# A change to a kernel

A Trainium2 kernel in Tile for eight cores. Each change is traced through the code before it is run; then its result is given, and at the end why.

## The inputs

From the reference program:

~~~python
D_MODEL = 1024
BATCH = 1
SEQ = 256
DEPTH = 2
D_FF = 2816
CHUNK = 128
A_GROUPS = 4
A_GROUP_CH = 128
A_HALF = A_GROUPS * A_GROUP_CH
N_HEADS = 8
HEAD_DIM = 64
ATT_W = N_HEADS * HEAD_DIM
IDX_HEADS = 8
IDX_DIM = 64
TOPK_MAX = 256
Q_BLOCK = 128
ROPE_THETA = 10000.0
EPS = 1e-6
SPLIT_SIZES = (A_HALF, A_HALF, ATT_W, ATT_W, ATT_W, IDX_HEADS * IDX_DIM, IDX_DIM, IDX_HEADS, D_MODEL, D_MODEL)
SPLIT_POINTS = tuple(int(v) for v in np.cumsum(SPLIT_SIZES)[:-1])
N_IN = int(sum(SPLIT_SIZES))
kernel_name = "hybrid_gmlp_dsa_macaron"
_drawn_inputs = setup_float32
def setup_float32(seed: int = 0) -> dict:
    key = jax.random.key(0)
    ks = jax.random.split(key, 20)
    f32 = jnp.float32
    def nrm(k, shape, scale):
        return jax.random.normal(k, shape, f32) * scale
    def gain(k, shape):
        return 1.0 + 0.05 * jax.random.normal(k, shape, f32)
    return {
        "x": jax.random.normal(ks[0], (BATCH, SEQ, D_MODEL), f32),
        "ffn1_norm": gain(ks[1], (DEPTH, D_MODEL)),
        "ffn1_w_gu": nrm(ks[2], (DEPTH, D_MODEL, 2 * D_FF), D_MODEL ** -0.5),
        "ffn1_w_down": nrm(ks[3], (DEPTH, D_FF, D_MODEL), D_FF ** -0.5),
        "mix_norm": gain(ks[4], (DEPTH, D_MODEL)),
        "w_in": nrm(ks[5], (DEPTH, D_MODEL, N_IN), D_MODEL ** -0.5),
        "b_gate": nrm(ks[6], (DEPTH, 2 * D_MODEL), 0.02),
        "gmlp_ln_g": gain(ks[7], (DEPTH, A_HALF)),
        "gmlp_ln_b": nrm(ks[8], (DEPTH, A_HALF), 0.02),
        "gmlp_w_s": nrm(ks[9], (DEPTH, A_GROUPS, CHUNK, CHUNK), 0.5 * CHUNK ** -0.5),
        "gmlp_b_s": 1.0 + 0.1 * jax.random.normal(ks[10], (DEPTH, A_GROUPS, CHUNK), f32),
        "w_pa": nrm(ks[11], (DEPTH, A_HALF, D_MODEL), A_HALF ** -0.5),
        "w_pb": nrm(ks[12], (DEPTH, ATT_W, D_MODEL), ATT_W ** -0.5),
        "w_out": nrm(ks[13], (DEPTH, D_MODEL, D_MODEL), D_MODEL ** -0.5),
        "ffn2_norm": gain(ks[14], (DEPTH, D_MODEL)),
        "ffn2_w_gu": nrm(ks[15], (DEPTH, D_MODEL, 2 * D_FF), D_MODEL ** -0.5),
        "ffn2_w_down": nrm(ks[16], (DEPTH, D_FF, D_MODEL), D_FF ** -0.5),
        "final_norm": gain(ks[17], (D_MODEL,)),
    }
def setup_float32(seed=0):
    import zlib
    import numpy as np
    out = dict(_drawn_inputs(seed))
    spreads = {}
    factors = {'b_gate': 8.0, 'gmlp_ln_g': 5.261, 'gmlp_ln_b': 8.0}
    for name, (base, spread) in spreads.items():
        noise = np.random.default_rng([zlib.crc32(name.encode()), seed]).standard_normal(out[name].shape)
        drawn = base * np.exp(spread * noise) if base else spread * noise
        out[name] = __import__('jax').numpy.asarray(drawn.astype(out[name].dtype))
    for name, factor in factors.items():
        out[name] = (out[name] * factor).astype(out[name].dtype)
    return out
def setup_inputs():
    return {k: jnp.asarray(v).astype(jnp.bfloat16) for k, v in setup_float32(0).items()}
~~~

## The kernel

This version passes the check below.

~~~python
from contextlib import ExitStack
import numpy as np
import ml_dtypes
from concourse import bass, mybir
BF = mybir.dt.bfloat16
F32 = mybir.dt.float32
AF = mybir.ActivationFunctionType
OP = mybir.AluOpType
AX = mybir.AxisListType
ALL = [list(range(8))]
C8 = ("core_a", "core_b", "hbm")
C4 = ("core_a", "core_b")
D, T, L, FF = 1024, 256, 2, 2816
FS = FF // 8
NEG = -1.0e30
SENT = -3.0e38
EPS = 1e-6
ATT = 64 ** -0.5
MT = [(0, 128), (128, 128), (256, 96)]
GC = 0.7978845608028654
GK = 0.044715
def input_shard_spec():
    return {
        "mix_norm": (None, C8),
        "ffn2_norm": (None, C8),
        "final_norm": (C8,),
        "ffn1_w_down": (None, C8, None),
        "ffn2_w_down": (None, C8, None),
        "gmlp_ln_g": (None, C8),
        "gmlp_ln_b": (None, C8),
        "gmlp_w_s": (None, C4, None, None),
        "gmlp_b_s": (None, C4, None),
        "w_pa": (None, None, C8),
        "w_pb": (None, None, C8),
        "w_out": (None, None, C8),
    }
def _tables():
    bf = ml_dtypes.bfloat16
    p = np.arange(128)
    t = np.arange(T, dtype=np.float64)
    inv = 10000.0 ** (-(2.0 * (p % 32)) / 64.0)
    ang = inv[:, None] * t[None, :]
    cos = np.cos(ang)
    sin = np.sin(ang) * np.where((p % 64) < 32, -1.0, 1.0)[:, None]
    ident = np.eye(128)
    sel = np.zeros((128, 2, 8))
    for g in range(2):
        sel[p, g, g * 4 + p // 32] = 1.0
    cf = np.concatenate([cos, sin], axis=1).astype(np.float32)
    perm = np.zeros((128, 128))
    swap = (p // 64) * 64 + ((p % 64) + 32) % 64
    perm[swap, p] = 1.0
    delta = (p[:, None] % 32 == np.arange(32)[None, :]).astype(np.float64)
    tril = np.tril(np.ones((128, 128)))
    rep = np.zeros((128, 128))
    rep[p % 32, p] = 1.0
    ones = np.tile(np.array([[1.0 / D, 4.0 / D]]), (128, 1))
    cb = np.concatenate([ident, perm, delta, ones, tril, -rep, sel.reshape(128, 16)], axis=1).astype(bf)
    s = np.arange(T)
    cz = np.zeros((8, 32, T), bf)
    for r in range(8):
        tok = np.concatenate([c * 128 + r * 16 + np.arange(16) for c in range(2)])
        cz[r] = np.where(s[None, :] <= tok[:, None], 0.0, NEG).astype(bf)
    return cf, cb, cz
def kernel(tc, ins, outs):
    nc = tc.nc
    PE, DVE, ACT, POOL, SP = nc.tensor, nc.vector, nc.scalar, nc.gpsimd, nc.sync
    cf_np, cb_np, cz_np = _tables()
    cf_d = nc.inline_tensor(cf_np, name="cf_tab")
    cb_d = nc.inline_tensor(cb_np, name="cb_tab")
    cz_d = nc.inline_tensor(cz_np, name="cz_tab")
    out = outs[0]
    pid_sp = SP.partition_id()
    pid_p = POOL.partition_id()
    pid_v = DVE.partition_id()
    ET = mybir.EngineType
    with ExitStack() as es:
        P = es.enter_context(tc.sbuf_pool(name="persist", bufs=1))
        WP = es.enter_context(tc.sbuf_pool(name="wts", bufs=2))
        W2 = es.enter_context(tc.sbuf_pool(name="work", bufs=2))
        PS = es.enter_context(tc.psum_pool(name="ps", bufs=2))
        es.enter_context(tc.manual_schedule(engines={ET.PE, ET.DVE, ET.Activation, ET.Pool, ET.SP}))
        def dep(inst, on):
            tc.add_manual_dep(inst.ins, on.ins.name, mybir.DependencyInfo(
                mybir.DependencyClass.Sync, mybir.DependencyReason.DATA), reason="pace")
        queue = []
        key = [None]
        def enq(cost, o, i, **kw):
            queue.append((cost, o, i, kw, key[0]))
        def need(*k):
            while any(q[4] == k for q in queue):
                pump(.01)
        def pump(budget, after=None):
            while queue and budget > 0:
                c, o, i, kw, _ = queue.pop(0)
                q = SP.dma_start(o, i, **kw)
                if after is not None:
                    dep(q, after)
                budget -= c
        wgu, wd, mw = {}, {}, [{} for _ in range(L)]
        def plan_gu(f, l, parts=(0, 1), step=2):
            if (f, l) not in wgu:
                wgu[f, l] = WP.tile([128, 8, 2, FS], BF, name="wgu")
            t = wgu[f, l]
            key[0] = ("gu", f, l)
            src = ins[f"ffn{f}_w_gu"][l].rearrange("(k p) (g c) -> p k g c", p=128, g=2)
            for q in parts:
                for kh in range(0, 8, step):
                    enq(.275 * step, t[:, kh:kh + step, q, :], src[:, kh:kh + step, q, bass.ds(pid_sp * FS, FS)])
        def plan_d(f, l, parts=(0, 1, 2)):
            if (f, l) not in wd:
                wd[f, l] = WP.tile([128, 3, D], BF, name="wd")
            t = wd[f, l]
            key[0] = ("d", f, l)
            src = ins[f"ffn{f}_w_down"][l]
            for j in parts:
                o, m = MT[j]
                enq(0.75, t[0:m, j, :], src[o:o + m, :])
        def w1(l, nm, shape, dt=BF):
            t = WP.tile(shape, dt, name=nm, bufs=1)
            mw[l][nm] = t
            key[0] = (nm, l)
            return t
        def plan_qk1(l):
            wi = ins["w_in"][l].rearrange("(k p) n -> p k n", p=128)
            t = w1(l, "qk1", [128, 8, 128])
            enq(.75, t[:, :, 0:64], wi[:, :, bass.ds(pid_sp * 64 + 2560, 64)])
            enq(.75, t[:, :, 64:128], wi[:, :, 3072:3136])
        def plan_wi(l):
            wi = ins["w_in"][l].rearrange("(k p) n -> p k n", p=128)
            t = w1(l, "wi", [128, 8, 8])
            enq(.45, t[:], wi[:, :, 3136:3144])
        def plan_qk2(l):
            wi = ins["w_in"][l].rearrange("(k p) n -> p k n", p=128)
            t = w1(l, "qk2", [128, 8, 128])
            enq(.75, t[:, :, 0:64], wi[:, :, bass.ds(pid_sp * 64 + 1024, 64)])
            enq(.75, t[:, :, 64:128], wi[:, :, bass.ds(pid_sp * 64 + 1536, 64)])
        def plan_vvu(l):
            wi = ins["w_in"][l].rearrange("(k p) n -> p k n", p=128)
            t = w1(l, "vvu", [128, 8, 192])
            enq(.75, t[:, :, 0:64], wi[:, :, bass.ds(pid_sp * 64 + 512, 64)])
            enq(.75, t[:, :, 64:128], wi[:, :, bass.ds(pid_sp * 64, 64)])
            enq(.75, t[:, :, 128:192], wi[:, :, bass.ds(pid_sp * 64 + 2048, 64)])
        def plan_g(l):
            wi = ins["w_in"][l].rearrange("(k p) n -> p k n", p=128)
            t = w1(l, "g", [128, 8, 2, 128])
            for j in range(2):
                for k in range(0, 8, 4):
                    enq(.75, t[:, k:k + 4, j, :], wi[:, k:k + 4, bass.ds(pid_sp * 128 + 3144 + j * 1024, 128)])
        def plan_small(l, pid=None):
            pid = pid_sp if pid is None else pid
            t = w1(l, "ws", [128, 128])
            enq(.2, t[:], ins["gmlp_w_s"][l, 0])
            t = w1(l, "bs", [128, 1])
            enq(.06, t[:], ins["gmlp_b_s"][l].rearrange("o p -> p o"), allow_slow_non_contiguous=True)
            t = w1(l, "lng", [128, 2, 64])
            enq(.1, t[:, 0, :], ins["gmlp_ln_g"][l:l + 1, :].broadcast_to([128, 64]))
            enq(.1, t[:, 1, :], ins["gmlp_ln_b"][l:l + 1, :].broadcast_to([128, 64]))
            t = w1(l, "bg", [128, 2])
            enq(.06, t[:], ins["b_gate"][l].rearrange("(j c) -> c j", j=2)[bass.ds(pid * 128, 128), :], allow_slow_non_contiguous=True)
        def plan_mix3(l):
            pa = w1(l, "pa", [64, 8, 128])
            enq(.75, pa[:], ins["w_pa"][l].rearrange("(r p) n -> p r n", p=64))
            pb = w1(l, "pb", [64, 8, 128])
            enq(.75, pb[:], ins["w_pb"][l].rearrange("(r p) n -> p r n", p=64))
            wo = w1(l, "wo", [128, 8, 128])
            wos = ins["w_out"][l].rearrange("(r p) n -> p r n", p=128)
            for k in range(0, 8, 4):
                enq(.75, wo[:, k:k + 4], wos[:, k:k + 4])
        xin = P.tile([128, 2, D], BF, name="xin")
        cb = P.tile([128, cb_np.shape[1]], BF, name="cb")
        identb, permb = cb[:, 0:128], cb[:, 128:256]
        delta32, onesb, trilb, nrepb = cb[:, 256:288], cb[:, 288:290], cb[:, 290:418], cb[:, 418:546]
        sel = cb[:, 546:562].rearrange("p (g h) -> p g h", g=2)
        g0 = P.tile([8, 128], BF, name="g0")
        SP.dma_start(xin[:, 0, :], ins["x"][0, 0:128, :])
        SP.dma_start(cb[:, 0:128], cb_d[:, 0:128])
        SP.dma_start(g0[:], ins["ffn1_norm"][0].rearrange("(k p) -> k p", p=128))
        SP.dma_start(xin[:, 1, :], ins["x"][0, 128:256, :])
        SP.dma_start(cb[:, 128:562], cb_d[:, 128:562])
        plan_d(1, 0, (0,))
        pump(99)
        plan_gu(1, 0)
        pump(99)
        plan_d(1, 0, (1, 2))
        pump(99)
        xown = P.tile([128, 2, 128], BF, name="xown")
        SP.dma_start(xown[:], ins["x"][0].rearrange("(c p) f -> p c f", p=128)[:, :, bass.ds(pid_sp * 128, 128)])
        gains = P.tile([128, 7], BF, name="gains")
        cf = P.tile([128, cf_np.shape[1]], F32, name="cf")
        cosT, sinT = cf[:, 0:256], cf[:, 256:512]
        identf = P.tile([128, 128], F32, name="identf")
        czb = P.tile([32, T], BF, name="czb")
        plan_qk1(0)
        plan_wi(0)
        key[0] = None
        enq(.8, cf[:], cf_d[:, :])
        enq(.1, czb[:], cz_d[bass.ds(pid_sp, 1), :, :].rearrange("o p s -> (o p) s"))
        plan_qk2(0)
        pump(99)
        plan_vvu(0)
        warm_t = P.tile([128, 512], BF, name="warm")
        POOL.memset(warm_t[:], 0.0)
        warm_p = PS.tile([128, 512], F32, name="w", bufs=1)
        mhalf = P.tile([128, 2], F32, name="mhalf")
        qscale = P.tile([128, 1], F32, name="qscale")
        DVE.memset(qscale[0:64], -ATT)
        DVE.memset(qscale[64:128], 1.0)
        early_t = P.tile([1, 16], BF, name="early")
        DVE.tensor_copy(early_t[:], warm_t[0:1, bass.ds(pid_v * 16, 16)])
        DVE.memset(mhalf[:], -0.5)
        hids = [P.tile([128, 384], BF, name=f"hid{h}") for h in range(2)]
        for t in hids:
            POOL.memset(t[:, FS:384], 0.0)
        gainf = P.tile([128, 7], F32, name="gainf")
        gainh = P.tile([128, 7], F32, name="gainh")
        xT = P.tile([128, 2, 128], F32, name="xT")
        xTg = P.tile([128, 2, 128], F32, name="xTg")
        xgt = [P.tile([128, 8, 128], BF, name=f"xg{i}") for i in range(4)]
        NX = 6 * L
        ssg = [P.tile([128, 8, 1], F32, name=f"ssg{i}") for i in range(NX)]
        rst = [P.tile([128, 8, 128], BF, name=f"rs{i}") for i in range(4)]
        qx = P.tile([128, 8, 2, 16], BF, name="qx")
        qxa = P.tile([128, 8, 2, 16], BF, name="qxa")
        kag = P.tile([128, 8, T], BF, name="kag")
        vag = P.tile([128, 8, 128], BF, name="vag")
        lst = P.tile([128, 8, 4], F32, name="lst")
        uag = P.tile([64, 8, T], BF, name="uag")
        oag = [P.tile([64, 8, 4, 32], BF, name=f"oag{g}") for g in range(2)]
        zag = [P.tile([128, 8, 128], BF, name=f"zag{h}") for h in range(2)]
        shared = xgt + ssg + rst + [qx, qxa, kag, vag, lst, uag] + oag + zag
        nex = 2 * NX + 4 * L + L * 10
        cc = es.enter_context(tc.collective(
            replica_groups=ALL, sems=nex, shared_outs=[t[:] for t in shared]))
        sems = list(cc.sems)
        def bcast(dst, src, dst_tile, repeat=None, rearrange=None, sizes=None):
            s = sems.pop(0)
            inc = cc.remote_dma_broadcast_einops(dst, src, remote_sem=s, repeat=repeat, rearrange=rearrange, sizes=sizes)
            cc.wait_inc(s, inc, acquire=[dst_tile[:]])
        act = ACT.activation
        cnt = [0]
        def warm(n, cols=512, after=None):
            for _ in range(n):
                i = PE.matmul(warm_p[:, 0:cols], warm_t[:, 0:128], warm_t[:, 0:cols], start=True, stop=True)
                if after is not None:
                    dep(i, after)
        def publish(h, ps, half, gi, final=False):
            o = Src()
            o.n = cnt[0]
            cnt[0] += 1
            o.x = xgt[o.n % 4]
            gs = gainh if half else gainf
            coef = 0.5 if half else 1.0
            o.x4 = 0 if gi in (2, 3, 6) else 1
            xb = W2.tile([128, 128], BF, name="xb", bufs=3)
            o.xb = DVE.scalar_tensor_tensor(xb[:], ps[:], gs[:, gi:gi + 1], xTg[:, h, :], OP.mult, OP.add)
            if final:
                pt = PS.tile([128, 128], BF, name="c")
                PE.transpose(pt[:], xb[:], identb)
            else:
                bcast(o.x[:], xb[:], o.x, repeat="R p f -> S p R f")
            DVE.scalar_tensor_tensor(xT[:, h, :], ps[:], coef, xT[:, h, :], OP.mult, OP.add)
            o.sq = W2.tile([128, 128], BF, name="sq")
            act(o.sq[:], xT[:, h, :], AF.Square)
            if final:
                xb = W2.tile([128, 128], BF, name="xbT", bufs=2)
                DVE.tensor_copy(xb[:], pt[:])
                bcast(o.x[:], xb[:], o.x, repeat="R p f -> S p R f")
            return o
        def publish2(o):
            p1 = PS.tile([128, 1], F32, name="c")
            PE.matmul(p1[:], o.sq[:], onesb[:, o.x4:o.x4 + 1], start=True, stop=True)
            ss = W2.tile([128, 1], F32, name="ss", bufs=3)
            DVE.tensor_scalar(ss[:], p1[:], (4.0 if o.x4 else 1.0) * EPS / 8, None, OP.add)
            n = o.n
            bcast(ssg[n][:], ss[:], ssg[n], repeat="R p f -> S p R f")
            def ssq():
                v = W2.tile([128, 1], F32, name="v", bufs=3)
                DVE.tensor_reduce(v[:], ssg[n][:, :, 0], AX.X, OP.add)
                return v
            o.ssq = ssq
        def regain(gnext):
            act(xTg[:], xT[:], AF.Copy, scale=gainf[:, gnext:gnext + 1])
        class Src:
            pass
        def rstd(o):
            v = o.ssq()
            r = W2.tile([128, 1], F32, name="r", bufs=4)
            POOL.tensor_tensor(r[:], v[:], mhalf[:, 0:1], OP.pow)
            return r
        def rbc(r, dst):
            ps = PS.tile([128, 128], F32, name="c")
            PE.matmul(ps[:], r[:].broadcast_to([128, 128]), identf, start=True, stop=True)
            act(dst, ps[:], AF.Copy)
        def ffn(f, l, S, gi, ri, final=False, pump0=0, pump1=(0, 0, 0), first=None, post=lambda: None, post2=None):
            wg, w_d = wgu[f, l], wd[f, l]
            need("gu", f, l)
            st8 = [Src(), Src()]
            def dgr(h):
                o = st8[h]
                o.dg = W2.tile([128, 128], BF, name="dgr")
                DVE.tensor_scalar(o.dg[:], identb, o.r[:], o.r[:], OP.mult, OP.mult)
            def gmm(h):
                o = st8[h]
                o.pg = PS.tile([128, FS], F32, name="a")
                for k in range(8):
                    i = PE.matmul(o.pg[:], S[h].x[:, k, :], wg[:, k, 0, :], start=k == 0, stop=k == 7)
                    if k == 0:
                        first = i
                return first
            def umm(h, tag="b"):
                o = st8[h]
                o.pu = PS.tile([128, FS], F32, name=tag, bufs=1 if tag == "b" else 2)
                for k in range(8):
                    i = PE.matmul(o.pu[:], S[h].x[:, k, :], wg[:, k, 1, :], start=k == 0, stop=k == 7)
                return i
            def gate(h):
                o = st8[h]
                th = W2.tile([128, FS], BF, name="th")
                act(th[:], o.pg[:], AF.Tanh, scale=o.r[:])
                o.a = W2.tile([128, FS], F32, name="a")
                DVE.scalar_tensor_tensor(o.a[:], th[:], 1.0, o.pg[:], OP.add, OP.mult)
            def hid(h):
                o = st8[h]
                DVE.tensor_tensor(hids[h][:, 0:FS], o.pu[:], o.a[:], OP.mult)
            def tr(h, eng):
                o = st8[h]
                pt = PS.tile([128, 3, 128], F32, name="c")
                for j in range(3):
                    PE.matmul(pt[:, j, :], hids[h][:, j * 128:j * 128 + 128], o.dg[:], start=True, stop=True)
                o.hT = W2.tile([128, 3, 128], BF, name="hT")
                if eng is ACT:
                    act(o.hT[:], pt[:], AF.Copy)
                else:
                    DVE.tensor_copy(o.hT[:], pt[:])
            def down(h, q):
                o = st8[h]
                if q == 0:
                    o.st = W2.tile([128, 8, 128], BF, name="st")
                for fts, tag in (((0, 1, 2, 3), "d"),) if q == 0 else (((4, 5), "d"), ((6, 7), "c")):
                    pd = PS.tile([128, len(fts), 128], F32, name=tag)
                    for fi, ft in enumerate(fts):
                        for j, (c0, m) in enumerate(MT):
                            i = PE.matmul(pd[:, fi, :], w_d[0:m, j, ft * 128:ft * 128 + 128], o.hT[0:m, j, :], start=j == 0, stop=j == 2)
                    if tag == "c" or q == 0:
                        act(o.st[:, fts[0]:fts[-1] + 1, :], pd[:], AF.Copy)
                    else:
                        DVE.tensor_copy(o.st[:, fts[0]:fts[-1] + 1, :], pd[:])
                if q == 1:
                    rr = rst[(ri * 2 + h) % 4]
                    bcast(rr[:], o.st[:], rr, rearrange="R p S f -> S p R f")
                return i
            def summ(h):
                rr = rst[(ri * 2 + h) % 4]
                ps = PS.tile([128, 128], F32, name="c")
                for k in range(8):
                    i = PE.matmul(ps[:], identb, rr[:, k, :], start=k == 0, stop=k == 7)
                o = publish(h, ps, False, gi, final)
                o.last = i
                return o
            st8[0].r = rstd(S[0])
            i = gmm(0)
            if not first:
                publish2(S[1])
            pump(pump0, i)
            if first:
                st8[1].r = rstd(S[1])
                gmm(1)
                pool_loads()
                gate(0)
                dgr(0)
                umm(0)
                hid(0)
                gate(1)
                dgr(1)
                umm(1, "d")
                tr(0, ACT)
                first()
            else:
                umm(0)
                gate(0)
                dgr(0)
                st8[1].r = rstd(S[1])
                regain(gi)
                gmm(1)
                hid(0)
                tr(0, ACT)
                gate(1)
                umm(1)
                dgr(1)
            need("d", f, l)
            down(0, 0)
            hid(1)
            tr(1, DVE)
            down(0, 1)
            i = down(1, 0)
            pump(pump1[0], i)
            i = down(1, 1)
            pump(pump1[1], i)
            post()
            if not post2:
                warm(2)
            o0 = summ(0)
            if final:
                publish2(o0)
            pump(pump1[2], o0.last)
            warm(1)
            o1 = summ(1)
            if not final:
                publish2(o0)
            if post2:
                post2()
            return [o0, o1]
        def swap_w(l):
            m = mw[l]
            m["qk1s"] = WP.tile([128, 8, 128], BF, name="qk1s", bufs=1)
            sw = m["qk1s"][:].rearrange("p k (b h c) -> p (k b) h c", b=2, h=2)
            so = m["qk1"][:].rearrange("p k (b h c) -> p (k b) h c", b=2, h=2)
            for q in range(2):
                DVE.tensor_copy(sw[:, :, q, :], so[:, :, 1 - q, :])
        def setup(l):
            m = mw[l]
            for nm in ("ws", "bs", "lng", "bg"):
                need(nm, l)
            wm = W2.tile([128, 128], BF, name="wm")
            rs = W2.tile([128, 1], F32, name="rs")
            DVE.scalar_tensor_tensor(wm[:], m["ws"][:], 1.0, trilb, OP.mult, OP.mult, accum_out=rs[:])
            pw = PS.tile([128, 128], BF, name="c")
            PE.transpose(pw[:], wm[:], identb)
            m["wsT"] = WP.tile([128, 128], BF, name="wsT", bufs=1)
            act(m["wsT"][:], pw[:], AF.Copy)
            m["bgf"] = WP.tile([128, 2], F32, name="bgf", bufs=1)
            DVE.tensor_scalar(m["bgf"][:], m["bg"][:], 0.5, None, OP.mult)
            DVE.tensor_scalar(rs[:], rs[:], 0.5, None, OP.mult)
            bsf = W2.tile([128, 1], F32, name="bsf")
            DVE.tensor_scalar(bsf[:], m["bs"][:], 0.5, None, OP.mult)
            m["gf"] = WP.tile([128, 64], F32, name="gf", bufs=1)
            DVE.tensor_scalar(m["gf"][:], m["lng"][:, 0, :], 0.5, None, OP.mult)
            m["bt"] = WP.tile([128, 64], F32, name="bt", bufs=1)
            DVE.tensor_scalar(m["bt"][:], m["lng"][:, 1, :], rs[:], bsf[:], OP.mult, OP.add)
        def mixer(l, S, gi, pumps):
            m = mw[l]
            R1 = W2.tile([128, 2, 128], BF, name="R1", bufs=1)
            QK = W2.tile([128, 2, 128], BF, name="QK", bufs=1)
            rb = W2.tile([128, 2, 128], F32, name="rb", bufs=1)
            hown = W2.tile([128, 8, 4, 2, 16], BF, name="hown", bufs=1)
            vt = W2.tile([128, 2, 64], BF, name="vt", bufs=1)
            ls = W2.tile([128, 2, 2], F32, name="ls", bufs=1)
            gx, gx2, yy = (W2.tile([128, 2, 128], F32, name=n_, bufs=1) for n_ in ("gx", "gx2", "yy"))
            G1, B1 = (W2.tile([128, 2, 64], F32, name=n_, bufs=1) for n_ in ("G1", "B1"))
            r = [None] * 2
            def mm8(w, h, tag="a"):
                pa = PS.tile([128, 128], F32, name=tag, bufs=1 if tag == "b" else 2)
                ii = []
                for k in range(8):
                    ii.append(PE.matmul(pa[:], w[:, k, :], S[h].x[:, k, :], start=k == 0, stop=k == 7))
                return pa, ii
            def cs(tab, h):
                return tab[:, h * 128:h * 128 + 128]
            def rope_mul(pa, tab, h, nm, scale=None):
                t = W2.tile([128, 128], F32, name=nm)
                if scale is not None:
                    DVE.scalar_tensor_tensor(t[:], pa[:], scale[:], cs(tab, h), OP.mult, OP.mult)
                else:
                    DVE.tensor_tensor(t[:], pa[:], cs(tab, h), OP.mult)
                return t
            def perm(xs):
                pb = PS.tile([128, 128], F32, name="b", bufs=1)
                PE.matmul(pb[:], permb, xs[:], start=True, stop=True)
                return pb
            def own(h):
                DVE.tensor_copy(hown[:, :, :, h, :], S[h].x[:, :, bass.ds(pid_v * 16, 16)].unsqueeze(2).broadcast_to([128, 8, 4, 16]))
            need("qk1", l)
            need("wi", l)
            need("qk2", l)
            pa0, ii = mm8(m["qk1"], 0)
            pump(pumps[0], ii[0])
            publish2(S[1])
            pb0, _ = mm8(m["qk1s"], 0, "b")
            t1 = rope_mul(pa0, cosT, 0, "t1")
            t2 = rope_mul(pb0, sinT, 0, "t2")
            r[0] = rstd(S[0])
            DVE.tensor_tensor(R1[:, 0, :], t1[:], t2[:], OP.add)
            own(0)
            pa1, _ = mm8(m["qk1"], 1)
            pb1, _ = mm8(m["qk1s"], 1, "b")
            t1 = rope_mul(pa1, cosT, 1, "t1")
            own(1)
            r[1] = rstd(S[1])
            t2 = rope_mul(pb1, sinT, 1, "t2")
            i = DVE.tensor_tensor(R1[:, 1, :], t1[:], t2[:], OP.add)
            bcast(qx[64:128], R1[0:64].rearrange("p c (s q) -> p c s q", s=8), qx, rearrange="R p c S q -> S p R c q")
            pump(pumps[1], i)
            need("vvu", l)
            rbc(r[0], rb[:, 0, :])
            pwi = PS.tile([128, 8], F32, name="c")
            for k in range(8):
                PE.matmul(pwi[:], hown[:, k].rearrange("p g c q -> p (g c q)"), m["wi"][:, k, :], start=k == 0, stop=k == 7)
            Wg = W2.tile([128, 2, 32], BF, name="Wg", bufs=1)
            wcol = W2.tile([128, 2], F32, name="wcol", bufs=1)
            for g in range(2):
                jk = W2.tile([128, 8], F32, name="jk")
                DVE.scalar_tensor_tensor(jk[:], pwi[:], 1.0, sel[:, g, :], OP.mult, OP.mult, accum_out=wcol[:, g:g + 1])
            for g in range(2):
                DVE.tensor_scalar(Wg[:, g, :], delta32, wcol[:, g:g + 1], None, OP.mult)
            xs, ta, tb = [], [], []
            pq = []
            for h in range(2):
                pa, _ = mm8(m["qk2"], h, "d")
                x_ = W2.tile([128, 128], BF, name="xs")
                act(x_[:], pa[:], AF.Copy, scale=qscale[:])
                xs.append(x_)
                pq.append(pa)
            rbc(r[1], rb[:, 1, :])
            pbA = perm(xs[0])
            for h in range(2):
                ta.append(rope_mul(pq[h], cosT, h, "ta", qscale))
            tb.append(rope_mul(pbA, sinT, 0, "tb"))
            kif = R1[64:128].rearrange("p c t -> p (c t)")
            qf = qx[64:128].rearrange("p r c q -> p (r c q)")
            rl = W2.tile([128, 2, T], BF, name="rl", bufs=1)
            psc = []
            for g in range(2):
                p_ = PS.tile([128, T], F32, name="a")
                PE.matmul(p_[:], qf[:, g * 128:g * 128 + 128], kif, start=True, stop=True)
                psc.append(p_)
            pbB = perm(xs[1])
            act(rl[:, 0, :], psc[0][:], AF.Relu)
            DVE.tensor_scalar(rl[:, 1, :], psc[1][:], 0.0, None, OP.max)
            pss = PS.tile([32, T], F32, name="c")
            PE.matmul(pss[:], identb[0:32, 0:32], czb[:], start=True, stop=False)
            for g in range(2):
                PE.matmul(pss[:], Wg[:, g, :], rl[:, g, :], start=False, stop=g == 1)
            tb.append(rope_mul(pbB, sinT, 1, "tb"))
            work = W2.tile([32, T], F32, name="wk", bufs=1)
            DVE.tensor_tensor(work[:], pss[:], rb[0:32].rearrange("p c t -> p (c t)"), OP.mult)
            for h in range(2):
                pv = PS.tile([128, 192], F32, name="d")
                for k in range(8):
                    PE.matmul(pv[:], S[h].x[:, k, :], m["vvu"][:, k, :], start=k == 0, stop=k == 7)
                act(gx[:, h, :], pv[:, 0:128], AF.Copy, scale=r[h][:])
                act(gx2[:, h, :], pv[:, 0:128], AF.Square, scale=r[h][:])
                act(vt[:, h, :], pv[:, 128:192], AF.Copy, scale=r[h][:])
            for h in range(2):
                POOL.tensor_tensor(ta[h][:], ta[h][:], tb[h][:], OP.add)
                POOL.tensor_tensor(QK[:, h, :], ta[h][:], rb[:, h, :], OP.mult)
            bcast(qxa[64:128], QK[0:64].rearrange("p c (s q) -> p c s q", s=8), qxa, rearrange="R p c S q -> S p R c q")
            bcast(kag[64:128], QK[64:128].rearrange("p c t -> p (c t)"), kag, repeat="R p f -> S p R f")
            bcast(vag[:], vt[:].rearrange("p c d -> p (c d)"), vag, repeat="R p f -> S p R f")
            tg = []
            def gates(j):
                need("g", l)
                p_ = PS.tile([128, 2, 128], F32, name="a")
                for h in range(2):
                    for k in range(8):
                        PE.matmul(p_[:, h, :], m["g"][:, k, j, :], S[h].x[:, k, :], start=k == 0, stop=k == 7)
                gs = W2.tile([128, 2, 128], F32, name="gs")
                act(gs[:], p_[:], AF.Copy)
                th = W2.tile([128, 2, 128], F32, name=f"tg{j}", bufs=1)
                tg.append((gs, th))
            def gate_mul(j):
                POOL.tensor_tensor(tg[j][0][:], tg[j][0][:], rb[:], OP.mult)
            def gate_tanh(j):
                act(tg[j][1][:], tg[j][0][:], AF.Tanh, scale=0.5, bias=m["bgf"][:, j:j + 1])
            def gelu1():
                DVE.scalar_tensor_tensor(gx2[:], gx2[:], 1.0 / GK, gx[:], OP.add, OP.mult)
                act(gx2[:], gx2[:], AF.Tanh, scale=GC * GK)
            def gelu2():
                jk = W2.tile([128, 64], F32, name="jk2")
                for h in range(2):
                    DVE.scalar_tensor_tensor(yy[:, h, 0:64], gx2[:, h, 0:64], 1.0, gx[:, h, 0:64], OP.add, OP.mult, accum_out=ls[:, h, 0:1])
                    act(jk[:], yy[:, h, 0:64], AF.Square, scale=512 ** -0.5, accum_out=ls[:, h, 1:2])
            def stat_send():
                bcast(lst[:], ls[:].rearrange("p h c -> p (h c)"), lst, repeat="R p f -> S p R f")
            def gelu3():
                DVE.scalar_tensor_tensor(yy[:, :, 64:128], gx2[:, :, 64:128], 1.0, gx[:, :, 64:128], OP.add, OP.mult)
            def ub_pre():
                POOL.tensor_tensor(G1[:], yy[:, :, 64:128], m["gf"][:].unsqueeze(1).broadcast_to([128, 2, 64]), OP.mult)
                POOL.tensor_tensor(B1[:], yy[:, :, 64:128], m["bt"][:].unsqueeze(1).broadcast_to([128, 2, 64]), OP.mult)
            st4 = W2.tile([128, 4], F32, name="st4")
            st42 = st4[:].rearrange("p (h c) -> p h c", h=2)
            m2 = W2.tile([128, 2], F32, name="m2")
            nmu = W2.tile([128, 2], F32, name="nmu")
            lr = W2.tile([128, 2], F32, name="lr")
            nb = W2.tile([128, 2], F32, name="nb")
            uT = W2.tile([64, 2, 128], BF, name="uT", bufs=1)
            vf = W2.tile([128, 2, 64], BF, name="vf", bufs=1)
            def ln1():
                DVE.tensor_reduce(st4[:], lst[:].rearrange("p r c -> p c r"), AX.X, OP.add)
            def ln2():
                DVE.scalar_tensor_tensor(m2[:], st42[:, :, 0], -1.0 / 512 ** 2, st42[:, :, 0], OP.mult, OP.mult)
            def ln3():
                DVE.tensor_tensor(m2[:], st42[:, :, 1], m2[:], OP.add)
                DVE.tensor_scalar(nmu[:], st42[:, :, 0], -1.0 / 512, None, OP.mult)
            def ln4():
                DVE.tensor_scalar(m2[:], m2[:], 0.0, 4 * EPS, OP.max, OP.add)
                POOL.tensor_tensor(lr[:], m2[:], mhalf[:], OP.pow)
                POOL.tensor_tensor(nb[:], nmu[:], lr[:], OP.mult)
                for h in range(2):
                    act(vf[:, h, :], yy[:, h, 0:64], AF.Identity, scale=lr[:, h:h + 1], bias=nb[:, h:h + 1])
            def uag_send():
                bcast(uag[:], uT[:].rearrange("p h t -> p (h t)"), uag, repeat="R p f -> S p R f")
            def causal():
                for g in range(2):
                    PE.matmul(psA[g][:], nrepb[0:32], czb[:], start=False, stop=False, skip_group_check=True)
            psA = [None, None]
            def heads(g):
                psA[g] = PS.tile([128, T], F32, name="d")
                for j in range(4):
                    h8 = g * 4 + j
                    PE.matmul(psA[g][j * 32:j * 32 + 32, :], qxa[64:128, h8].rearrange("p c q -> p (c q)"), kag[64:128, h8, :],
                              start=True, stop=False, skip_group_check=True)
            gates(0)
            fill = {
                4: [gelu1, lambda: gate_mul(0)],
                6: [gelu2, stat_send, lambda: gates(1)],
                7: [gelu3, ub_pre, lambda: gate_mul(1), lambda: gate_tanh(0)],
                8: [lambda: heads(0), lambda: heads(1), causal, lambda: gate_tanh(1), lambda: regain(gi)],
                10: [ln1],
                11: [ln2],
                12: [ln3],
                13: [ln4],
            }
            step = 0
            warm(2)
            for it in range(8):
                m8 = W2.tile([32, 8], F32, name="m8")
                i = DVE.max(m8[:], work[:])
                pump(pumps[2][it], i)
                for f_ in fill.get(step, ()):
                    f_()
                step += 1
                i = DVE.match_replace(work[:], m8[:], work[:], SENT)
                if 3 <= it <= 6:
                    warm(2, after=i)
                for f_ in fill.get(step, ()):
                    f_()
                step += 1
            mkb = W2.tile([32, T], BF, name="mkb", bufs=1)
            pump(1.6, i)
            i = DVE.tensor_scalar(mkb[:], work[:], -2.0e38, NEG, OP.is_gt, OP.mult)
            for g in range(2):
                PE.matmul(psA[g][:], nrepb[0:32], mkb[:], start=False, stop=True, skip_group_check=True)
            prs = []
            ubs = []
            for h in range(2):
                pm = PS.tile([128, 64], F32, name="a")
                PE.matmul(pm[:], m["wsT"][:], vf[:, h, :], start=True, stop=True)
                ubs.append(pm)
            warm(3)
            for g in range(2):
                mn = W2.tile([128, 1], F32, name="mn")
                DVE.tensor_reduce(mn[:], psA[g][:], AX.X, OP.min)
                pr = W2.tile([128, T], BF, name="pr")
                sme = W2.tile([128, 1], F32, name="sme")
                act(pr[:], psA[g][:], AF.Exp, scale=-1.0, bias=mn[:], accum_out=sme[:])
                prs.append((pr, sme))
            for g in range(2):
                uf = W2.tile([128, 64], F32, name="uf")
                DVE.tensor_tensor(uf[:], ubs[g][:], G1[:, g, :], OP.mult)
                ubs[g] = uf
            def norm(g):
                rc = W2.tile([128, 1], F32, name="rc")
                DVE.reciprocal(rc[:], prs[g][1][:])
                dg = W2.tile([128, 128], BF, name="dg")
                yield
                DVE.tensor_scalar(dg[:], identb, rc[:], None, OP.mult)
                pt = PS.tile([128, 2, 128], F32, name="a")
                for j in range(2):
                    PE.matmul(pt[:, j, :], prs[g][0][:, j * 128:j * 128 + 128], dg[:], start=True, stop=True)
                pT = W2.tile([128, 2, 128], BF, name="pT")
                pTs.append(pT)
                if g == 0:
                    act(pT[:], pt[:], AF.Copy)
                    yield
                else:
                    yield
                    DVE.tensor_copy(pT[:], pt[:])
                yield
            def ubt(g):
                ub = W2.tile([128, 64], BF, name="ub")
                DVE.tensor_tensor(ub[:], ubs[g][:], B1[:, g, :], OP.add)
                return ub
            pTs = []
            n0, n1 = norm(0), norm(1)
            next(n0)
            ub0 = ubt(0)
            next(n0)
            warm(1)
            next(n1)
            ub1 = ubt(1)
            next(n1)
            next(n1)
            for g, ub in enumerate((ub0, ub1)):
                pu = PS.tile([64, 128], BF, name="c")
                PE.transpose(pu[:], ub[:], identb)
                act(uT[:, g, :], pu[:], AF.Copy)
            uag_send()
            for g in range(2):
                po = PS.tile([64, 4, 32], F32, name="d")
                for j in range(4):
                    for kb in range(2):
                        PE.matmul(po[:, j, :], vag[:, g * 4 + j, kb * 64:kb * 64 + 64], pTs[g][:, kb, j * 32:j * 32 + 32], start=kb == 0, stop=kb == 1)
                ob = W2.tile([64, 4, 32], BF, name="ob")
                if g == 0:
                    act(ob[:], po[:], AF.Copy)
                else:
                    i = DVE.tensor_copy(ob[:], po[:])
                bcast(oag[g][:].rearrange("p r h q -> p r (h q)"), ob[:].rearrange("p h q -> p (h q)"), oag[g], repeat="R p f -> S p R f")
            pump(pumps[3], i)
            warm(6)
            for nm in ("pa", "pb", "wo"):
                need(nm, l)
            zas = []
            for h in range(2):
                py = PS.tile([128, 128], F32, name="c")
                for k in range(8):
                    PE.matmul(py[:], m["pa"][:, k, :], uag[:, k, h * 128:h * 128 + 128], start=k == 0, stop=k == 7)
                za = W2.tile([128, 128], F32, name="za")
                DVE.scalar_tensor_tensor(za[:], tg[0][1][:, h, :], 1.0, py[:], OP.add, OP.mult)
                zas.append(za)
            for h in range(2):
                py = PS.tile([128, 8, 16], F32, name="a")
                for k in range(8):
                    PE.matmul(py[:], m["pb"][:, k, :], oag[k // 4][:, :, k % 4, h * 16:h * 16 + 16], start=k == 0, stop=k == 7)
                zb = W2.tile([128, 128], F32, name="zb")
                DVE.scalar_tensor_tensor(zb[:], tg[1][1][:, h, :], 1.0, py[:].rearrange("p r q -> p (r q)"), OP.add, OP.mult)
                z = W2.tile([128, 128], BF, name="z")
                DVE.tensor_tensor(z[:], zb[:], zas[h][:], OP.add)
                bcast(zag[h][:], z[:], zag[h], repeat="R p f -> S p R f")
            warm(5)
            res = []
            for h in range(2):
                po = PS.tile([128, 128], F32, name="a")
                for k in range(8):
                    PE.matmul(po[:], m["wo"][:, k, :], zag[h][:, k, :], start=k == 0, stop=k == 7)
                res.append(publish(h, po, True, gi))
            publish2(res[0])
            warm(2)
            return res
        warm(6)
        pgm = PS.tile([128, 8], BF, name="c")
        PE.transpose(pgm[:], g0[:], identb[0:8, 0:8])
        g0f = P.tile([128, 8], F32, name="g0f")
        DVE.tensor_copy(g0f[:], pgm[:])
        S0 = []
        for h in range(2):
            o = Src()
            xt = xgt[2 + h]
            o.x = xt
            ss0 = P.tile([128, 1], F32, name=f"ss0_{h}")
            S0.append((o, xt, ss0))
        def load_x(h):
            o, xt, ss0 = S0[h]
            for q in range(2):
                pt = PS.tile([128, 4, 128], BF, name="d")
                for j in range(4):
                    k = q * 4 + j
                    PE.transpose(pt[:, j, :], xin[:, h, k * 128:k * 128 + 128], identb)
                DVE.tensor_tensor(xt[:, q * 4:q * 4 + 4, :], pt[:], g0f[:, q * 4:q * 4 + 4].unsqueeze(2).broadcast_to([128, 4, 128]), OP.mult)
            jk = W2.tile([128, D], BF, name="jkx", bufs=1)
            act(jk[:], xin[:, h, :], AF.Square, scale=2.0 * D ** -0.5, accum_out=ss0[:])
            DVE.tensor_scalar(ss0[:], ss0[:], 4 * EPS, None, OP.add)
            o.ssq = lambda: ss0
        load_x(0)
        POOL.tensor_copy(identf[:], identb)
        load_x(1)
        def pool_loads():
            for j, nm in ((2, "mix_norm"), (4, "ffn2_norm")):
                POOL.dma_start(gains[:, j:j + 2], ins[nm].rearrange("l p -> p l"), allow_slow_non_contiguous=True)
            POOL.dma_start(gains[:, 1:2], ins["ffn1_norm"][1:2, bass.ds(pid_p * 128, 128)].rearrange("l p -> p l"), allow_slow_non_contiguous=True)
            POOL.dma_start(gains[:, 6:7], ins["final_norm"].rearrange("(p o) -> p o", o=1), allow_slow_non_contiguous=True)
            keep = list(queue)
            queue.clear()
            plan_small(0, pid_p)
            while queue:
                c, o, i, kw, _ = queue.pop(0)
                POOL.dma_start(o, i, **kw)
            queue.extend(keep)
        def own_x():
            for h in range(2):
                pt = PS.tile([128, 128], BF, name="c")
                PE.transpose(pt[:], xown[:, h, :], identb)
                act(xT[:, h, :], pt[:], AF.Copy)
        def own_gain():
            DVE.tensor_copy(gainf[:, 1:7], gains[:, 1:7])
            DVE.tensor_scalar(gainh[:, 1:7], gainf[:, 1:7], 0.5, None, OP.mult)
            regain(2)
        S = [s[0] for s in S0]
        plan_g(0)
        for l in range(L):
            last = l == L - 1
            g2 = 6 if last else 1
            S = ffn(1, l, S, 2 + l, 2 * l, pump0=(0, 5.4)[l], pump1=((0, 0, .7), (0, 0, 0))[l], post=lambda: (own_gain() if l == 0 else None, swap_w(l)), post2=lambda: setup(l),
                    first=own_x if l == 0 else None)
            if l == 0:
                plan_mix3(l)
            plan_gu(2, l)
            plan_d(2, l)
            if l == 0:
                plan_gu(1, l + 1)
            S = mixer(l, S, 4 + l, ((1.4, 2.9, (.5, 0, .5, 0, .5, 1, .5, 1), 1.0), (.7, 1.5, (.5, 0, .5, 0, .5, .5, .5, .5), 1.0))[l])
            if not last:
                plan_d(1, l + 1)
                plan_qk1(l + 1)
                plan_wi(l + 1)
                plan_small(l + 1)
                plan_qk2(l + 1)
                plan_vvu(l + 1)
                plan_g(l + 1)
                plan_mix3(l + 1)
            S = ffn(2, l, S, g2, 2 * l + 1, final=last, pump0=6, pump1=(.7, 0, .7) if l == 0 else (0, 0, 0))
        publish2(S[1])
        for h in range(2):
            rr = rstd(S[h])
            ot = W2.tile([128, D], BF, name="ot", bufs=2)
            DVE.tensor_scalar(ot[:], S[h].x[:].rearrange("p r f -> p (r f)"), rr[:], None, OP.mult)
            SP.dma_start(out[0, h * 128:h * 128 + 128, :], ot[:])
~~~

## The check

Each version is built for the chip and then run in the instruction-level simulator with its race detector on. The run must end, and the outputs must be finite and agree with the reference within bounds. A version can fail by a data race, a semaphore race, a deadlock, NaN or inf, wrong values, a read of memory that it has not written, or a refusal by the build. The simulator fills memory that was never written with NaN and refuses most reads of bytes that still belong to an earlier tile. Tile gives a tile its slot at its first write; tiles of one tag take their slots in the order in which the code first writes them, while other ready work may be reordered; a deadlock over slots is found when the kernel is built.

## Change 1, to the kernel above

~~~diff
--- before.py
+++ after.py
@@ -244,7 +244,7 @@
                 i = PE.matmul(warm_p[:, 0:cols], warm_t[:, 0:128], warm_t[:, 0:cols], start=True, stop=True)
                 if after is not None:
                     dep(i, after)
-        def publish(h, ps, half, gi, final=False):
+        def publish(h, ps, half, gi, final=False, hook=lambda: None):
             o = Src()
             o.n = cnt[0]
             cnt[0] += 1
@@ -257,6 +257,7 @@
             if final:
                 pt = PS.tile([128, 128], BF, name="c")
                 PE.transpose(pt[:], xb[:], identb)
+                hook()
             else:
                 bcast(o.x[:], xb[:], o.x, repeat="R p f -> S p R f")
             DVE.scalar_tensor_tensor(xT[:, h, :], ps[:], coef, xT[:, h, :], OP.mult, OP.add)
@@ -267,8 +268,8 @@
                 DVE.tensor_copy(xb[:], pt[:])
                 bcast(o.x[:], xb[:], o.x, repeat="R p f -> S p R f")
             return o
-        def publish2(o):
-            p1 = PS.tile([128, 1], F32, name="c")
+        def publish2(o, tag="c"):
+            p1 = PS.tile([128, 1], F32, name=tag, bufs=1 if tag == "b" else 2)
             PE.matmul(p1[:], o.sq[:], onesb[:, o.x4:o.x4 + 1], start=True, stop=True)
             ss = W2.tile([128, 1], F32, name="ss", bufs=3)
             DVE.tensor_scalar(ss[:], p1[:], (4.0 if o.x4 else 1.0) * EPS / 8, None, OP.add)
@@ -308,10 +309,12 @@
                     if k == 0:
                         first = i
                 return first
-            def umm(h, tag="b"):
+            def umm(h, tag="b", mid=None):
                 o = st8[h]
                 o.pu = PS.tile([128, FS], F32, name=tag, bufs=1 if tag == "b" else 2)
                 for k in range(8):
+                    if mid and k == 4:
+                        mid()
                     i = PE.matmul(o.pu[:], S[h].x[:, k, :], wg[:, k, 1, :], start=k == 0, stop=k == 7)
                 return i
             def gate(h):
@@ -350,12 +353,12 @@
                     rr = rst[(ri * 2 + h) % 4]
                     bcast(rr[:], o.st[:], rr, rearrange="R p S f -> S p R f")
                 return i
-            def summ(h):
+            def summ(h, hook=lambda: None):
                 rr = rst[(ri * 2 + h) % 4]
                 ps = PS.tile([128, 128], F32, name="c")
                 for k in range(8):
                     i = PE.matmul(ps[:], identb, rr[:, k, :], start=k == 0, stop=k == 7)
-                o = publish(h, ps, False, gi, final)
+                o = publish(h, ps, False, gi, final, hook)
                 o.last = i
                 return o
             st8[0].r = rstd(S[0])
@@ -373,9 +376,7 @@
                 hid(0)
                 gate(1)
                 dgr(1)
-                umm(1, "d")
-                tr(0, ACT)
-                first()
+                umm(1, "d", lambda: tr(0, ACT))
             else:
                 umm(0)
                 gate(0)
@@ -390,6 +391,8 @@
                 dgr(1)
             need("d", f, l)
             down(0, 0)
+            if first:
+                first()
             hid(1)
             tr(1, DVE)
             down(0, 1)
@@ -401,15 +404,15 @@
             if not post2:
                 warm(2)
             o0 = summ(0)
-            if final:
-                publish2(o0)
             pump(pump1[2], o0.last)
-            warm(1)
-            o1 = summ(1)
+            if not final:
+                warm(3)
+            o1 = summ(1, (lambda: publish2(o0, "b")) if final else (lambda: None))
             if not final:
                 publish2(o0)
             if post2:
                 post2()
+                warm(2)
             return [o0, o1]
         def swap_w(l):
             m = mw[l]
@@ -423,12 +426,9 @@
             for nm in ("ws", "bs", "lng", "bg"):
                 need(nm, l)
             wm = W2.tile([128, 128], BF, name="wm")
+            m["wm"] = wm
             rs = W2.tile([128, 1], F32, name="rs")
             DVE.scalar_tensor_tensor(wm[:], m["ws"][:], 1.0, trilb, OP.mult, OP.mult, accum_out=rs[:])
-            pw = PS.tile([128, 128], BF, name="c")
-            PE.transpose(pw[:], wm[:], identb)
-            m["wsT"] = WP.tile([128, 128], BF, name="wsT", bufs=1)
-            act(m["wsT"][:], pw[:], AF.Copy)
             m["bgf"] = WP.tile([128, 2], F32, name="bgf", bufs=1)
             DVE.tensor_scalar(m["bgf"][:], m["bg"][:], 0.5, None, OP.mult)
             DVE.tensor_scalar(rs[:], rs[:], 0.5, None, OP.mult)
@@ -438,6 +438,12 @@
             DVE.tensor_scalar(m["gf"][:], m["lng"][:, 0, :], 0.5, None, OP.mult)
             m["bt"] = WP.tile([128, 64], F32, name="bt", bufs=1)
             DVE.tensor_scalar(m["bt"][:], m["lng"][:, 1, :], rs[:], bsf[:], OP.mult, OP.add)
+        def setup2(l):
+            m = mw[l]
+            pw = PS.tile([128, 128], BF, name="c")
+            PE.transpose(pw[:], m["wm"][:], identb)
+            m["wsT"] = WP.tile([128, 128], BF, name="wsT", bufs=1)
+            act(m["wsT"][:], pw[:], AF.Copy)
         def mixer(l, S, gi, pumps):
             m = mw[l]
             R1 = W2.tile([128, 2, 128], BF, name="R1", bufs=1)
@@ -515,7 +521,6 @@
             pbA = perm(xs[0])
             for h in range(2):
                 ta.append(rope_mul(pq[h], cosT, h, "ta", qscale))
-            tb.append(rope_mul(pbA, sinT, 0, "tb"))
             kif = R1[64:128].rearrange("p c t -> p (c t)")
             qf = qx[64:128].rearrange("p r c q -> p (r c q)")
             rl = W2.tile([128, 2, T], BF, name="rl", bufs=1)
@@ -524,16 +529,17 @@
                 p_ = PS.tile([128, T], F32, name="a")
                 PE.matmul(p_[:], qf[:, g * 128:g * 128 + 128], kif, start=True, stop=True)
                 psc.append(p_)
-            pbB = perm(xs[1])
             act(rl[:, 0, :], psc[0][:], AF.Relu)
             DVE.tensor_scalar(rl[:, 1, :], psc[1][:], 0.0, None, OP.max)
             pss = PS.tile([32, T], F32, name="c")
             PE.matmul(pss[:], identb[0:32, 0:32], czb[:], start=True, stop=False)
             for g in range(2):
                 PE.matmul(pss[:], Wg[:, g, :], rl[:, g, :], start=False, stop=g == 1)
-            tb.append(rope_mul(pbB, sinT, 1, "tb"))
+            tb.append(rope_mul(pbA, sinT, 0, "tb"))
+            pbB = perm(xs[1])
             work = W2.tile([32, T], F32, name="wk", bufs=1)
             DVE.tensor_tensor(work[:], pss[:], rb[0:32].rearrange("p c t -> p (c t)"), OP.mult)
+            tb.append(rope_mul(pbB, sinT, 1, "tb"))
             for h in range(2):
                 pv = PS.tile([128, 192], F32, name="d")
                 for k in range(8):
@@ -611,6 +617,7 @@
                     PE.matmul(psA[g][j * 32:j * 32 + 32, :], qxa[64:128, h8].rearrange("p c q -> p (c q)"), kag[64:128, h8, :],
                               start=True, stop=False, skip_group_check=True)
             gates(0)
+            setup2(l)
             fill = {
                 4: [gelu1, lambda: gate_mul(0)],
                 6: [gelu2, stat_send, lambda: gates(1)],
@@ -791,7 +798,7 @@
         for l in range(L):
             last = l == L - 1
             g2 = 6 if last else 1
-            S = ffn(1, l, S, 2 + l, 2 * l, pump0=(0, 5.4)[l], pump1=((0, 0, .7), (0, 0, 0))[l], post=lambda: (own_gain() if l == 0 else None, swap_w(l)), post2=lambda: setup(l),
+            S = ffn(1, l, S, 2 + l, 2 * l, pump0=(0, 6.3)[l], pump1=((0, 0, .7), (0, 0, 0))[l], post=lambda: (own_gain() if l == 0 else None, swap_w(l)), post2=lambda: setup(l),
                     first=own_x if l == 0 else None)
             if l == 0:
                 plan_mix3(l)
@@ -799,7 +806,7 @@
             plan_d(2, l)
             if l == 0:
                 plan_gu(1, l + 1)
-            S = mixer(l, S, 4 + l, ((1.4, 2.9, (.5, 0, .5, 0, .5, 1, .5, 1), 1.0), (.7, 1.5, (.5, 0, .5, 0, .5, .5, .5, .5), 1.0))[l])
+            S = mixer(l, S, 4 + l, ((1.4, 2.9, (.5, 0, .5, 0, .5, 1, .5, 1), 1.0), (1.4, 1.5, (.5, 0, .5, 0, .5, .5, .5, .5), 1.0))[l])
             if not last:
                 plan_d(1, l + 1)
                 plan_qk1(l + 1)
@@ -809,10 +816,15 @@
                 plan_vvu(l + 1)
                 plan_g(l + 1)
                 plan_mix3(l + 1)
-            S = ffn(2, l, S, g2, 2 * l + 1, final=last, pump0=6, pump1=(.7, 0, .7) if l == 0 else (0, 0, 0))
+            S = ffn(2, l, S, g2, 2 * l + 1, final=last, pump0=6, pump1=(0, 0, .7) if l == 0 else (0, 0, 0))
         publish2(S[1])
-        for h in range(2):
-            rr = rstd(S[h])
-            ot = W2.tile([128, D], BF, name="ot", bufs=2)
-            DVE.tensor_scalar(ot[:], S[h].x[:].rearrange("p r f -> p (r f)"), rr[:], None, OP.mult)
-            SP.dma_start(out[0, h * 128:h * 128 + 128, :], ot[:])
+        r0 = rstd(S[0])
+        ot = [W2.tile([128, D], BF, name="ot", bufs=2) for _ in range(2)]
+        xo = [S[h].x[:].rearrange("p r f -> p (r f)") for h in range(2)]
+        DVE.tensor_scalar(ot[0][:], xo[0], r0[:], None, OP.mult)
+        SP.dma_start(out[0, 0:128, :], ot[0][:])
+        r1 = rstd(S[1])
+        DVE.tensor_scalar(ot[1][:, 0:640], xo[1][:, 0:640], r1[:], None, OP.mult)
+        act(ot[1][:, 640:], xo[1][:, 640:], AF.Copy, scale=r1[:])
+        SP.dma_start(out[0, 128:256, 0:640], ot[1][:, 0:640])
+        ACT.dma_start(out[0, 128:256, 640:], ot[1][:, 640:])
~~~

### Trace

**Step 1. Hunks in order.**
- `publish`: new `hook`, called after the final transpose into tag "c".
- `publish2`: the tag of `p1` is selectable, with `bufs` 1 for "b" and 2 otherwise.
- `umm`: `mid` runs before k = 4.
- `summ`: passes `hook` on.
- First ffn: `tr(0, ACT)` moves inside `umm(1, "d")`, and `first()` moves behind `down(0, 0)`.
- ffn tail: the final `publish2(o0)` moves into the second `summ` on tag "b"; `warm` counts change.
- `setup` splits: `pw` and `wsT` go to `setup2`, after `gates(0)`. `m["wm"]` keeps the tile.
- Mixer: `perm(xs[1])` and both "tb" products move later; tag "b" has one slot.
- Pump budgets: 5.4 to 6.3, .7 to 1.4, and one .7 to 0.
- Output tail: the second `ot` is split at column 640 between DVE and ACT, with one store on the ACT queue.

**Step 2. PSUM space.** The tags remain w 1, a 2, b 1, c 2 and d 2, which is 8 banks. `p1` on "b" declares `bufs=1`, the same as `umm` and `perm`. A `[128, 3, 128]` fp32 tile is 1536 bytes, within one bank.

**Step 3. `tr(0)` inside `umm(1, "d")`.** Does interleaving break the open accumulation? The group starts at k = 0 in a "d" bank. The three matmuls of `tr` write a "c" bank, each with `start=True`. The Trainium skill's PSUM page confines a first matmul's clear to the 2 KiB bank it writes, so partial sums k 0..3 survive. The inputs `hids[0]` and `dg` come from `hid(0)` and `dgr(0)`, both earlier on DVE. `hid(0)` needs `umm(0)`, already ahead on PE. ACT reaches the `hT` copy after `gate(1)`, which needs only `gmm(1)`. No ring of waits forms.

**Step 4. `first()` after `down(0, 0)`.** "d" slots: `umm(1)` holds one until `hid(1)`, and `down(0, 0)` takes the other. The next "d" tile is in `down(0, 1)`, emitted after `hid(1)`, so its release is reachable. `own_x` uses two "c" tiles, each emptied by `act(xT[:, h, :], pt[:], AF.Copy)`. The first reader of `xT` is `regain(2)` within `post()`, later on the ACT queue, and `publish` is later still. The bytes are written before they are read. In `gmm`, `first` is a local name and does not disturb the parameter.

**Step 5. Final publish.** Could the hook stall "c" or "b"? `summ(0)` takes c0 for `ps` and c1 for `pt`; `summ(1)` takes c0 once DVE has read the old sum, and c1 once `DVE.tensor_copy(xb[:], pt[:])` has run in publish(0). `p1` takes "b", last read by `hid(1)`. PE order is eight sums, transpose, `p1`; `p1` waits for `o0.sq` from ACT, whose input is publish(0)'s DVE update. DVE order is `xb`, `ss`, then the `xT` update; `ss` waits for `p1`, behind a transpose that needs only `xb`. No cycle exists. Broadcast order is o0.x, o0 ss, o1.x, o1 ss, the same as before, so `sems.pop(0)` hands out the same semaphores and their number is unchanged. `o0.ssq` is set by the hook before `rstd(S[0])`. Non-final calls still run `publish2(o0)`.

**Step 6. `setup2`.** `wm` has two slots and one tile per layer, so it still holds its data. The mixer's "c" sequence is rbc, `pwi`, rbc, `pss`, then `pw`. `pw` needs the second rbc's slot, freed by an ACT copy emitted earlier. `wsT` is written by ACT ahead of `PE.matmul(pm[:], m["wsT"][:], ...)`. In layer 1 its single slot waits for layer 0's `pm` matmuls, long past. `m["bt"]` still takes `rs` in `setup`, independent of the transpose.

**Step 7. Single "b" slot in the mixer.** PE order is perm A, two `psc`, three `pss` matmuls, perm B. DVE order is ta0, ta1, `rl[:, 1]`, tb0, `work`, tb1. Does perm B, waiting for tb0, close a loop? tb0 waits for perm A and for `rl[:, 1]`, which needs `psc[1]`; all of these precede perm B. `work` waits for `pss`, also before perm B. tb1 waits for perm B, whose wait is tb0, two places earlier. It drains. The `pv` tiles on "d" need `pq` freed by the ACT scale copies and by ta0 and ta1, all already queued. Pool adds `tb` after both are written.

**Step 8. Pumps.** Entering layer 0's ffn2 the queue holds two down pieces, eight `gu(1,1)`, three `d(1,1)` and the mixer weights. `pump0=6` takes 1.5 + 4.4 = 5.9 and then the first `d(1,1)`. Old later pumps took the other two; now only one goes. At layer 1, 6.3 covers the third `d(1,1)` .75, qk1 1.5, wi .45, small .52, qk2 1.5 (4.72) and vvu to 6.22; the remaining .08 pops the third vvu. Thus `need("d", 1, 1)` finds everything issued. The mixer's 1.4 takes g1 and g2 and the 1.5 takes g3 and g4, which `need` formerly forced. From `pa` onward the positions coincide. The slots of `vvu` and `g` were last read in mixer 0, so no SP wait depends on later SP work. FIFO order is unchanged.

**Step 9. Output tail.** `ot` has two slots for two tiles. DVE writes columns 0..639 and ACT 640..1023, which are disjoint, and each store reads just the range written. `AF.Copy` with `scale=r1[:]` is the form already used for `gx`, and an fp32 `[128, 1]` scale is a legal ACTIVATE operand. The skill's DMA page allows HWDGE stores from ACT. Could that store overtake the activation's data? Tile generates a dependency from the tile accesses, so the ACT queue waits for it. ACT's read of `xo[1]` falls under `acquire=[dst_tile[:]]`, and `r1` also depends on the later statistics exchange. The two halves of `out` do not overlap.

**Step 10. Remaining places.** Added `warm` calls write only `warm_p`, on PE. No new SBUF tile grows a pool, and every arithmetic expression keeps its operands.

**Step 11. Forecast.** No fault was found. The riskiest new access is perm B's write into the one "b" bank, closed by `tb.append(rope_mul(pbA, sinT, 0, "tb"))` standing before `pbB = perm(xs[1])`. Next is ACT's read of the received `xo[1]`, closed by the acquire on that tile. The version should pass.

Verdict before the run: it passes the check (chance of passing: 88 in 100).

### Result

The version passed the check.

## Why change 1 passed

A near version deadlocked:

~~~text
concourse.bass_interp.DeadlockException: Deadlock detected!
Tile c_2084 (needed by I-2085, InstMatmult from kernel.py::273) is waiting for a slot of tag 'c' (without tag= or offset=, a tile's tag is its name) of pool 'ps' (bufs=2); all of that tag's slots are held by c_2071, c_2082.
If the tiles on a line above must be live at the same time, raise bufs= for their tag or give some of them another tag.
Core 0, ins I-2087, InstTensorScalarPtr from kernel.py::275 deadlocked waiting for instruction I-2085, InstMatmult from kernel.py::273 to complete in instruction I-2087
[cut]
~~~

From that version to this one:

~~~diff
--- before.py
+++ after.py
@@ -269,6 +269,6 @@
                 bcast(o.x[:], xb[:], o.x, repeat="R p f -> S p R f")
             return o
-        def publish2(o):
-            p1 = PS.tile([128, 1], F32, name="c")
+        def publish2(o, tag="c"):
+            p1 = PS.tile([128, 1], F32, name=tag, bufs=1 if tag == "b" else 2)
             PE.matmul(p1[:], o.sq[:], onesb[:, o.x4:o.x4 + 1], start=True, stop=True)
             ss = W2.tile([128, 1], F32, name="ss", bufs=3)
@@ -408,5 +408,5 @@
             if not final:
                 warm(3)
-            o1 = summ(1, (lambda: publish2(o0)) if final else (lambda: None))
+            o1 = summ(1, (lambda: publish2(o0, "b")) if final else (lambda: None))
             if not final:
                 publish2(o0)
~~~

The fragile place is the second `summ` of the last ffn. When `hook()` runs, both "c" slots hold its own tiles: `ps`, still to be read by the `xT` update, and `pt`, still to be read by `DVE.tensor_copy(xb[:], pt[:])`. Both reads come after the hook in DVE order.

In the near version `p1` also asked for "c". The message reports this: c_2084 waits for a slot, c_2071 and c_2082 hold both (`ps` and `pt`: the ten numbers between them fit the eight sum matmuls, the `xb` tile and its instruction, and 2083 fits the transpose), and I-2087, the `ss` instruction on DVE, waits for matmul I-2085. DVE stood at `ss`, so neither later read could free a slot. It is a ring made by in-order DVE and two slots.

`publish2(o0, "b")` breaks the ring. The one "b" slot was last held by `umm(1)`'s tile, whose reader `hid(1)` precedes the hook on DVE. Beyond what stands ahead of it in PE order, `p1` therefore waits only for that read and for `o0.sq`, whose `xT` update belongs to the first `publish`.

In the kernel before the change, `publish2(o0)` stood before `summ(1)`, so neither of these two tiles was live yet. The deciding rule is Tile's own: a tile's release depends on all its accesses, so its slot frees only after the last one. The message shows both slots still held.

The trace in hindsight. The forecast was right. Step 5 decided it: it put `p1` on "b", "last read by `hid(1)`", and set out the DVE order `xb`, `ss`, `xT` update in which nothing `p1` needs comes later. It did not say that tag "c" would have closed a ring there; the near run shows that. Step 11 named perm B as riskiest, which step 7 had closed by the tb0 read.

The pump recount in step 8 holds: 5.9, then 4.72 and 6.22 with .08 left. Two statements are incomplete. Step 3 says `gate(1)` needs only `gmm(1)`, but its `scale=o.r[:]` also waits for `rstd(S[1])`, which stands earlier on Pool. Step 6 leaves out the "c" tile of the mixer's `publish2(S[1])`, which comes before the first `rbc`; `pw` still takes the second `rbc`'s slot. Neither changes a conclusion.

The result settles slot progress for "b", "c" and "d" when built; no chip run is printed.

To carry over. When a helper that allocates a PSUM tile is moved inside another routine, count the tiles of that tag still live at the call, and check whether their last readers stand behind the helper's own instructions on the same engine.
